# A change to a kernel

A Trainium2 kernel in Tile. Each change is traced through the code before it is run; then its result is given, and at the end why.

## The inputs

From the reference program:

~~~python
D_MODEL = 2048
BATCH = 1
SEQ = 256
DEPTH = 1
HEAD_DIM = 64
N_HEADS_SWA = 16
N_KV_SWA = 2
N_HEADS_FOX = 16
WINDOW = 128
BLOCK = 128
D_FF = 5632
CONV_WIDTH = 3
EPS = 1e-6
D_SWA = N_HEADS_SWA * HEAD_DIM
D_KV_SWA = N_KV_SWA * HEAD_DIM
D_FOX = N_HEADS_FOX * HEAD_DIM
D_MIX = D_SWA + D_FOX
D_IN = D_SWA + 2 * D_KV_SWA + 3 * D_FOX + N_HEADS_FOX
kernel_name = "hymba_swa_sink_fox_alibi_convffn"
_drawn_inputs = setup_inputs
def setup_inputs(seed: int = 0) -> dict:
    key = jax.random.key(seed)
    ks = jax.random.split(key, 17)
    f32 = jnp.float32
    nrm = lambda k, shape, s: jax.random.normal(k, shape, f32) * s
    gain = lambda k, n: 1.0 + 0.05 * jax.random.normal(k, (DEPTH, n), f32)
    return {
        "x": jax.random.normal(ks[0], (BATCH, SEQ, D_MODEL), f32),
        "pre_mix_g": gain(ks[1], D_MODEL),
        "w_in": nrm(ks[2], (DEPTH, D_MODEL, D_IN), D_MODEL ** -0.5),
        "b_forget": 2.0 + 0.5 * jax.random.normal(ks[3], (DEPTH, N_HEADS_FOX), f32),
        "sinks": nrm(ks[4], (DEPTH, N_HEADS_SWA), 1.0),
        "grp_swa_g": gain(ks[5], D_SWA),
        "grp_fox_g": gain(ks[6], D_FOX),
        "w_out": nrm(ks[7], (DEPTH, D_MIX, D_MODEL), D_MIX ** -0.5),
        "post_mix_g": gain(ks[8], D_MODEL),
        "pre_ffn_g": gain(ks[9], D_MODEL),
        "w_up": nrm(ks[10], (DEPTH, D_MODEL, 2 * D_FF), D_MODEL ** -0.5),
        "conv_w": nrm(ks[11], (DEPTH, CONV_WIDTH, 2 * D_FF), CONV_WIDTH ** -0.5),
        "conv_b": nrm(ks[12], (DEPTH, 2 * D_FF), 0.02),
        "w_down": nrm(ks[13], (DEPTH, D_FF, D_MODEL), D_FF ** -0.5),
        "post_ffn_g": gain(ks[14], D_MODEL),
    }
def setup_inputs(seed=0):
    import zlib
    import numpy as np
    out = dict(_drawn_inputs(seed))
    spreads = {}
    factors = {'conv_b': 3.541}
    for name, (base, spread) in spreads.items():
        noise = np.random.default_rng([zlib.crc32(name.encode()), seed]).standard_normal(out[name].shape)
        drawn = base * np.exp(spread * noise) if base else spread * noise
        out[name] = __import__('jax').numpy.asarray(drawn.astype(out[name].dtype))
    for name, factor in factors.items():
        out[name] = (out[name] * factor).astype(out[name].dtype)
    return out
~~~

## The kernel

This version passes the check below. Parts that the changes do not touch are left out, as marked.

~~~python
from contextlib import ExitStack
import concourse.bass as bass
import concourse.tile as tile
from concourse import mybir
from concourse._compat import with_exitstack
from concourse.masks import make_identity
F32 = mybir.dt.float32
F32R = mybir.dt.float32r
BF16 = mybir.dt.bfloat16
AF = mybir.ActivationFunctionType
ALU = mybir.AluOpType
AX = mybir.AxisListType
PSUM = bass.MemoryType.PSUM
DRAM = bass.MemoryType.DRAM
P = 128
S = 256
D = 2048
DFF = 5632
H = 16
KT = D // P
EPS = 1e-6
NEG = -1e30
FHALF = 22
# ... lines 24 to 32 stand in the diff
                 w_down, post_ffn_g, out):
    nc = tc.nc
    pe, act, dve, pool, sp = nc.tensor, nc.scalar, nc.vector, nc.gpsimd, nc.sync
    xf, of = x[0], out[0]
    w_in, w_out, w_up, w_down = w_in[0], w_out[0], w_up[0], w_down[0]
    conv_w = conv_w[0]
    const = ctx.enter_context(tc.tile_pool(name="const", bufs=1))
    main = ctx.enter_context(tc.tile_pool(name="main", bufs=1))
    wp = ctx.enter_context(tc.tile_pool(name="wp", bufs=4))
    small = ctx.enter_context(tc.tile_pool(name="small", bufs=4))
    ps = ctx.enter_context(tc.tile_pool(name="ps", bufs=1, space=PSUM))
    ctx.enter_context(tc.manual_schedule(engines={mybir.EngineType.PE}))
    def bank(tag="acc"):
        return ps.tile([P, 512], F32, tag=tag, bufs=4, name="bank_" + tag)
    now, todo = [0], {}
    def tick():
        now[0] += 1
# ... lines 50 to 53 left out
    UNIT = 1024
    WB = 5
    def w_load(src, a, c, pin=False):
        raw = wp.tile([P, UNIT], F32, tag="raw", bufs=5, name="raw")
        i = sp.dma_start(raw[:, :a * c].rearrange("p (a c) -> p a c", a=a), src)
        if pin:
            tc.keep_in_program_order(i)
        return raw, a, c
    LOW = 56
    def w_parts(n, keep=None, still=False):
        if keep and keep[0] is None:
            return keep[1]
        if keep:
            return [keep[0].tile([P, UNIT], F32R, tag="h" + x, bufs=keep[1], name="w" + x)[:, :n]
                    for x in ("hi", "lo")]
        hi = wp.tile([P, UNIT], F32R, tag="whi", bufs=WB, name="whi")
        lo = wp.tile([P, UNIT + 128], F32R, tag="wlo", bufs=WB, name="wlo")
        c = LOW if still else 0
        return [hi[:, :n], lo[:, c:c + n]]
    def w_high(unit, keep=None, still=False):
        raw, a, c = unit
        n = a * c
        hi, lo = w_parts(n, keep, still)
        act.copy(hi, raw[:, :n])
        def low():
            dve.tensor_tensor(lo, raw[:, :n], hi.bitcast(F32), op=ALU.subtract)
        return [x.rearrange("p (a c) -> p a c", a=a) for x in (hi, lo)], low
    def w_split(unit, pin=False, keep=None, begun=None, between=None, still=False):
        raw, a, c = unit
        n = a * c
        hi, lo = begun or w_parts(n, keep, still)
        for i in range(2 if between else 1):
            cs = slice(i * 512, i * 512 + 512) if between else slice(0, n)
            if i:
                between()
            if not between or i:
                i1 = act.copy(hi[:, cs], raw[:, cs])
                if pin:
                    tc.keep_in_program_order(i1)
            i2 = dve.tensor_tensor(lo[:, cs], raw[:, cs], hi[:, cs].bitcast(F32), op=ALU.subtract)
            if pin:
                tc.keep_in_program_order(i2)
        return [x.rearrange("p (a c) -> p a c", a=a) for x in (hi, lo)]
    def w_unit(src, a, c, keep=None):
        return w_split(w_load(src, a, c), keep=keep)
    def w_rows(w, k0, a, c0, c):
        return w[k0 * P:(k0 + a) * P, c0:c0 + c].rearrange("(a p) c -> p a c", p=P)
# ... lines 101 to 106 left out
    const.tile([P, 120], F32, tag="room", name="room_c")
    small.tile([P, 112], F32, tag="room", bufs=1, name="room_s")
    gpre = const.tile([16, P], F32, tag="gpre", name="gpre")
    act.dma_start(gpre, pre_mix_g.rearrange("o (a p) -> (o a) p", p=P))
    x_in = main.tile([P, 2, D], F32, tag="x", name="x_in")
    xv = xf.rearrange("(t p) c -> p t c", p=P)
    first = [[], []]
    head = wp.tile([P, UNIT], F32, tag="raw", bufs=5, name="raw")
    for i in range(2):
        cs = slice(i * 256, (i + 1) * 256)
        tc.keep_in_program_order(sp.dma_start(x_in[:, :, cs], xv[:, :, cs]))
        tc.keep_in_program_order(
            sp.dma_start(head[:, i * 512:(i + 1) * 512].rearrange("p (a c) -> p a c", a=2),
                         w_rows(w_in, i * 2, 2, 1024, 256)))
    first[0].append((head, 4, 256))
    first[1].append(w_load(w_rows(w_in, 0, 4, 0, 256), 4, 256, True))
    def first_load(c):
        cs = slice(c * 512, (c + 1) * 512)
        tc.keep_in_program_order(sp.dma_start(x_in[:, :, cs], xv[:, :, cs]))
        for i, c0 in enumerate((1024, 0)):
            first[i].append(w_load(w_rows(w_in, c * 4, 4, c0, 256), 4, 256, True))
# ... lines 128 to 146 left out
    hT = main.tile([P, KT, 512], F32R, tag="hT", name="hT")
    def to_T(srcs, t0, n, g0, pin=False):
        for part in range(2):
            for kt, tb in srcs:
                hi = hT[:, kt, t0:t0 + n]
                gk = gcol[:, g0 + kt:g0 + kt + 1]
                if part == 0:
                    i = act.activation(hi, tb, AF.Copy, scale=gk)
                else:
                    i = dve.scalar_tensor_tensor(hT[:, kt, 256 + t0:256 + t0 + n], tb, gk,
                                                 hi.bitcast(F32), op0=ALU.mult, op1=ALU.subtract)
                if pin:
                    tc.keep_in_program_order(i)
# ... lines 160 to 163 left out
    def row_of(dgs, bk):
        for t, dg in enumerate(dgs):
            pe.matmul(bk[:, t * P:(t + 1) * P], ones, dg, start=True, stop=True)
        return bk[:, 0:256]
    def unit_T(parts, u, banks, ticks=True, halves=False):
        hi, lo = parts
        def high(a):
            kt = u * 4 + a
            for m, b in enumerate(banks):
                pe.matmul(b, hi[:, a, m * P:(m + 1) * P], hT[:, kt, :], start=(kt == 0),
                          stop=(kt == KT - 1))
        def low(a):
            for m, b in enumerate(banks):
                pe.matmul(b[:, 256:512], lo[:, a, m * P:(m + 1) * P],
# ... lines 178 to 191 left out
    def proj_T(w, c0, banks):
        for v in (0, 2):
            parts = [w_split(w_load(w_rows(w, u * 4, 4, c0, 256), 4, 256), still=True)
                     for u in (v, v + 1)]
            steps = [(u, a) for u in range(2) for a in range(4)]
            def high(u, a):
                kt = (v + u) * 4 + a
                for m, b in enumerate(banks):
                    pe.matmul(b, parts[u][0][:, a, m * P:(m + 1) * P], hT[:, kt, :],
                              start=(kt == 0), stop=(kt == KT - 1))
            def low(u, a):
                for m, b in enumerate(banks):
                    pe.matmul(b[:, 256:512], parts[u][1][:, a, m * P:(m + 1) * P],
                              hT[:, (v + u) * 4 + a, 0:256], start=False, stop=False)
            for n, (u, a) in enumerate(steps[:-1]):
# ... lines 207 to 209 left out
            for n, (u, a) in enumerate(steps):
# ... lines 211 to 215 left out
    def proj_T4(w, c0, banks, begun=None):
        parts = {}
        def get(*us):
            for u in us:
                parts[u] = w_split(w_load(w_rows(w, u * 4, 4, c0, 256), 4, 256), still=True)
        def high(kt):
            u, a = divmod(kt, 4)
            for m, b in enumerate(banks):
                pe.matmul(b, parts[u][0][:, a, m * P:(m + 1) * P], hT[:, kt, :],
                          start=(kt == 0), stop=(kt == KT - 1))
        def low(kt):
            u, a = divmod(kt, 4)
            for m, b in enumerate(banks):
# ... lines 229 to 243 left out
    def mm3(b, lhs, t, hi, lo, cols, first, last):
        h, l = lhs[:, t * P:(t + 1) * P], lhs[:, 256 + t * P:256 + (t + 1) * P]
        for i, (a, r) in enumerate(((h, hi), (h, lo), (l, hi))):
            pe.matmul(b, a, r[:, cols], start=(first and i == 0), stop=(last and i == 2))
    def split(hi, lo, src):
        act.copy(hi, src)
        dve.tensor_tensor(lo, src, hi.bitcast(F32), op=ALU.subtract)
    with tc.tile_pool(name="mixp", bufs=1) as mp:
        oT = [mp.tile([P, 512], F32R, tag="oT", bufs=16, name=f"oT{j}") for j in range(16)]
        sqs = mp.tile([P, 2, S], F32, tag="sqs", name="sqs")
        att = tc.tile_pool(name="att", bufs=1)
# ... lines 255 to 257 left out
        def x_part(c, k2s, tag="att"):
            srcs = []
            for k2 in k2s:
                for j in range(2):
                    if tag == "acc" or j == 0:
                        tb = bank(tag)
                    kt = c * 4 + k2 * 2 + j
                    for t in range(2):
                        pe.transpose(tb[:, j * 256 + t * P:j * 256 + (t + 1) * P],
                                     x_in[:, t, kt * P:(kt + 1) * P], ident)
                    srcs.append((kt, tb[:, j * 256:(j + 1) * 256]))
            to_T(srcs, 0, 256, 0, True)
        squares = [(c, t) for c in range(4) for t in range(2)]
        def x_square(n):
            for _ in range(n):
                c, t = squares.pop(0)
                tc.keep_in_program_order(
                    act.activation(junk, x_in[:, t, c * 512:(c + 1) * 512], AF.Square,
                                   accum_out=sqx[t][:, c:c + 1]))
        scrs = [main.tile([P, D], F32, tag=f"y{i}", name=f"scr{i}") for i in range(2)]
# ... lines 278 to 288 left out
        begun = w_parts(UNIT, still=True)
        tc.keep_in_program_order(dve.tensor_copy(begun[0][:, 0:512], head[:, 0:512]))
# ... lines 291 to 319 left out
        sp.dma_start(gst[0:16, :], pre_ffn_g.rearrange("o (a p) -> (o a) p", p=P))
        sp.dma_start(gst[16:24, :], grp_swa_g.rearrange("o (a p) -> (o a) p", p=P))
        sp.dma_start(gst[24:32, :], grp_fox_g.rearrange("o (a p) -> (o a) p", p=P))
        bfb = const.tile([P, H], F32, tag="bfb", name="bfb")
        sp.dma_start(bfb, b_forget[0].partition_broadcast(P))
        snk = const.tile([P, H], F32, tag="snk", name="snk")
        sp.dma_start(snk, sinks[0].partition_broadcast(P))
# ... lines 327 to 344 left out
        vpb = main.tile([P, 2, 8, 2, 2, 64], F32R, tag="x", name="vpb")
# ... lines 346 to 349 left out
        c_dram = tc.dram_tile([H, S], F32, name="c_dram")
# ... lines 351 to 367 left out
        def attend(j, q, ki, values, table, h0, sink, at, shared=False):
# ... lines 369 to 371 left out
            def scores():
# ... lines 373 to 375 left out
                for n, (a, b) in enumerate(passes):
                    for e, r in enumerate(halves):
                        pe.matmul(sb[e][:, 0:256], a[r, P:256], b[r, :], start=(n == 0),
                                  stop=(n == 2))
                for e, r in enumerate(halves):
                    pe.matmul(sb[e][:, 256:512].rearrange("p (i c) -> p i c", i=2), qh[r, 0:P],
                              keys[r, ki:ki + NK + 1:NK, 0:P], start=True, stop=False)
                for e, r in enumerate(halves):
                    pe.matmul(sb[e][:, 256:384], ql[r, 0:P], kh[r, 0:P], start=False, stop=True)
                nm = small.tile([P, 2, 2], F32, tag="nm", name="nm")
                for t, cs in tiles:
                    for e in range(2):
                        if t == 0:
                            dve.tensor_tensor(p[:, e, cs], sb[e][:, 384:512], p[:, e, cs],
                                              op=ALU.add)
                        dve.tensor_tensor_reduce(
                            p[:, e, cs], sb[e][:, cs], p[:, e, cs], -1.0,
# ... lines 393 to 400 left out
                for t, cs in tiles:
                    for e in range(2):
                        act.activation(p[:, e, cs], p[:, e, cs], AF.Exp, bias=nm[:, t, e:e + 1],
# ... lines 404 to 407 left out
                for t, cs in tiles:
                    for e in range(2):
                        dve.tensor_scalar(p[:, e, cs], p[:, e, cs], rs[:, t, e:e + 1], None,
                                          op0=ALU.mult)
            def transposes():
# ... lines 413 to 416 left out
                for e in range(2):
                    pb = bank("att")
                    for i, c in enumerate((256, 0, P)):
                        pe.transpose(pb[:, i * P:(i + 1) * P], p[:, e, c:c + P], ident)
                    split(st["h"][:, e, :], st["l"][:, e, :], pb[:, :384])
            def weighted():
# ... lines 423 to 425 left out
                first, second = slice(0, 256), slice(256, 384)
                if shared:
                    for n, p in enumerate((ph, pl)):
                        pe.matmul(ov, values(0), p[:, :, first], start=(n == 0), stop=False)
                    for n, p in enumerate((ph, pl)):
                        pe.matmul(ov[:, :, P:256], values(1), p[:, :, second], start=False,
# ... lines 432 to 435 left out
                    for e, r in enumerate(halves):
# ... lines 437 to 440 left out
                for e, r in enumerate(halves):
# ... lines 442 to 446 left out
                    pe.matmul(ov[:, :, P:256], values(e, 1), p[:, :, second], start=False,
# ... lines 448 to 452 left out
            def pv():
                if shared:
                    sq = ap.tile([P, 256], F32, tag="sqo", bufs=1, name="sqo")
                for r, o in weighted():
# ... lines 457 to 459 left out
                    hi, lo = oT[j][r, 0:256], oT[j][r, 256:512]
# ... lines 461 to 463 left out
                    dve.scalar_tensor_tensor(lo, o, g, hi.bitcast(F32), op0=ALU.mult,
# ... lines 465 to 487 left out
        def fox_pair(p, q, ki, at):
            def table(t):
                cb = ap.tile([P, 2, 256], F32, tag="cb", bufs=2, name="cb")
                sp.dma_start(cb.rearrange("p e k -> p (e k)"),
# ... lines 492 to 505 left out
        def kv_a():
# ... lines 507 to 509 left out
            sp.dma_start(ksw[64:128, :], k32[0:64, :])
            sp.dma_start(ksw[0:64, :], k32[64:128, :])
            for i, (e_src, o_src) in enumerate(((k32, ksw), (ksw, k32))):
                for r, src in zip(halves, (e_src, o_src)):
                    split(khi[i][r, :], klo[i][r, :], src[r, :])
# ... lines 515 to 533 left out
        for p0, npair, cols in ((0, 3, 384), (3, 3, 384), (6, 2, 272)):
            b2 = [bank(), bank()]
            c0 = 3328 + p0 * P
            per = 3 if cols == 272 else 2
            for k0 in range(0, KT, per):
                na = min(per, KT - k0)
                hi, lo = w_unit(w_rows(w_in, k0, na, c0, cols), na, cols)
                for a in range(na):
                    kt = k0 + a
                    for t, b in enumerate(b2):
                        mm3(b[:, :cols], hT[:, kt, :], t, hi[:, a, :], lo[:, a, :],
# ... lines 545 to 547 left out
            for t, b in enumerate(b2):
# ... lines 549 to 563 left out
        def cumsum():
# ... lines 565 to 569 left out
            sp.dma_start(c_dram, cT)
# ... lines 571 to 596 left out
        mix_sb = [main.tile([P, 2, D // 2], F32, tag=f"y{i}", name=f"mix_sb{i}")
# ... lines 598 to 600 left out
        def out_half(half, evac, chunks):
            for n in chunks:
                b2 = [bank(), bank()]
                for u in range(4):
                    hi, lo = w_unit(w_rows(w_out, half * 8 + u * 2, 2, n * 512, 512), 2, 512)
                    for a in range(2):
                        k = u * 2 + a
                        for t in range(2):
                            mm3(b2[t], oT[half * 8 + k], t, hi[:, a, :], lo[:, a, :],
                                slice(0, 512), k == 0, k == 7)
                        tick()
                for t, b in enumerate(b2):
# ... lines 613 to 620 left out
        sp.dma_start(gbc, post_mix_g[0].partition_broadcast(P))
        x_sb = main.tile([P, 2, D], F32, tag="x", name="x_sb")
        for t in range(2):
            sp.dma_start(x_sb[:, t, :], xf[t * P:(t + 1) * P, :])
        msq = [small.tile([P, 5], F32, tag=f"msq{t}", bufs=1, name=f"msq{t}") for t in range(2)]
        def evac_b(t, n, b, h=None):
            i, cs = (n, slice(0, 512)) if h is None else (4 if h else n,
                                                          slice(h * 256, h * 256 + 256))
            m = mix[t][n][:, cs]
            dve.scalar_tensor_tensor(m, b[:, cs], rstd_b[t], m, op0=ALU.mult, op1=ALU.add)
            act.activation(junk[:, cs], m, AF.Square, accum_out=msq[t][:, i:i + 1])
            pool.tensor_tensor(m, m, gbc[:, n * 512:(n + 1) * 512][:, cs], op=ALU.mult)
        out_half(1, evac_b, range(2))
        hT2 = main.tile([P, KT, 512], F32R, tag="hT", name="hT2")
        hT = hT2
        x_dram = tc.dram_tile([S, D], F32, name="x_dram")
# ... lines 637 to 645 left out
        def turn(t, n):
            tb = bank("att")
            for j in range(4):
                c = n * 512 + j * P
                pe.transpose(tb[:, j * P:(j + 1) * P], x_sb[:, t, c:c + P], ident)
            kts = [(n * 4 + j, tb[:, j * P:(j + 1) * P]) for j in range(4)]
# ... lines 652 to 666 left out
        def out_cols(n, t, cs):
            b = bank()
            for k, hi, lo in kept[n]:
                mm3(b[:, cs], oT[8 + k], t, hi, lo, cs, k == 0, k == 7)
            return b
        order = tc.manual_schedule(engines={mybir.EngineType.Activation, mybir.EngineType.DVE,
                                            mybir.EngineType.Pool})
        order.__enter__()
# ... lines 675 to 677 left out
        for n in (2, 3):
            for u in range(4):
                raw = w_load(w_rows(w_out, 8 + u * 2, 2, n * 512, 512), 2, 512)
                (hi, lo), low = w_high(raw, (hp, 4) if n == 2 else None)
                low()
                kept[n] += [(u * 2 + a, hi[:, a, :], lo[:, a, :]) for a in range(2)]
# ... lines 684 to 688 left out
        def gate_unit(u):
            (hi, lo), low = w_high(w_load(w_rows(w_up, u * 4, 4, 0, 256), 4, 256),
                                       still=True)
            gate.extend((hi[:, i, :], lo[:, i, :]) for i in range(4))
# ... lines 693 to 700 left out
        turns = [turn(0, 0), turn(0, 1)]
        for high, _ in turns:
# ... lines 703 to 705 left out
        for _, low in turns:
# ... lines 707 to 709 left out
        turns = [turn(0, 2), turn(0, 3)]
        for high, _ in turns:
            high()
        turns[0][1]()
        evac_b(1, 2, out_cols(2, 1, slice(256, 512)), 1)
        turns[1][1]()
# ... lines 716 to 719 left out
    with tc.tile_pool(name="ffn", bufs=1) as fp:
        cst = fp.tile([88, 4, P], F32, tag="cst", name="cst")
        for k in range(3):
            act.dma_start(cst[:, k, :], conv_w[k].rearrange("(a p) -> a p", p=P))
        act.dma_start(cst[:, 3, :], conv_b[0].rearrange("(a p) -> a p", p=P))
        cw = fp.tile([P, 4, 88], F32, tag="cw", name="cw")
        rowf = fp.tile([P, 256], F32, tag="rowf", name="rowf")
        def ffn_tables():
            for t in range(2):
                st2 = small.tile([P, 1], F32, tag="st", name="st_x")
                dve.tensor_reduce(st2, sq2[t], axis=AX.X, op=ALU.add)
                dffn.append(diag_of(rstd_of(st2, D, f"rffn{t}")))
            def rows():
                cbk = bank("att")
                for k in range(4):
                    pe.transpose(cbk[:, k * 88:(k + 1) * 88], cst[:, k, :], ident[:88, :88])
                dve.tensor_copy(cw.rearrange("p k c -> p (k c)"), cbk[:, :352])
                dve.tensor_copy(rowf, row_of(dffn, bank("att")))
            return rows
        NU = 4
# ... lines 740 to 753 stand in the diff
            return r[-1]
        conv_room()
        y_half = {}
        def y_at(t, c0, c1):
            h = c0 // UNIT
            if h not in y_half:
                y_half[h] = main.tile([P, 2, D // 2], F32, tag=f"y{h}", name=f"y_sb{h}")
            return y_half[h][:, t, c0 - h * UNIT:c1 - h * UNIT]
        def conv(b, ch, dst_tag):
            u = ubuf[cnt[0] % NU]
            cnt[0] += 1
            c = from_ring("cs")
            act.copy(c, b[:, 256:512])
            dve.tensor_tensor(u[:, 2:258], b[:, 0:256], c, op=ALU.add)
            pool.tensor_tensor(u[:, 2:258], u[:, 2:258], rowf, op=ALU.mult)
            y = from_ring(dst_tag)
# ... lines 770 to 776 left out
        def first_gate():
            banks = [bank(), bank()]
            def one(t, u):
# ... lines 780 to 787 left out
                for lower, kt in steps:
                    hi, lo = gate[kt]
                    for m, b in enumerate(banks):
                        ms = slice(m * P, (m + 1) * P)
                        if lower:
                            pe.matmul(b[:, 256 + ls.start:256 + ls.stop], lo[:, ms],
# ... lines 794 to 817 left out
        def token_sums(y0, y1, into=None, park=None):
            s = fp.tile([P, 4, P], F32, tag="cst", name="s")
            a11, a21 = y0[:, 0:P], y0[:, P:256]
            a12, a22 = y1[:, 0:P], y1[:, P:256]
            dve.tensor_tensor(s[:, 0, :], a21, a22, op=ALU.add)
            dve.tensor_tensor(s[:, 2, :], a11, a21, op=ALU.subtract)
            dve.tensor_tensor(s[:, 1, :], s[:, 0, :], a11, op=ALU.subtract)
            dve.tensor_tensor(s[:, 3, :], a12, s[:, 1, :], op=ALU.subtract)
            s = s.rearrange("p k c -> p (k c)")
            if park is not None:
                tc.keep_in_program_order(sp.dma_start(park, s))
            else:
                split(into[:, 0:512], into[:, 512:UNIT], s)
        def product(b, lh, ll, rhs, cols, first, last, to=None):
            hi, lo = rhs
            for i, (a, r) in enumerate(((lh, hi), (lh, lo), (ll, hi))):
                pe.matmul(b[:, to] if to else b, a, r[:, cols], start=(first and i == 0),
                          stop=(last and i == 2))
# ... lines 836 to 842 stand in the diff
            def parts(src, n, into=None):
                hi, lo = into or w_parts(n)
                i1 = act.copy(hi, src)
                i2 = dve.tensor_tensor(lo, src, hi.bitcast(F32), op=ALU.subtract)
                tail[0] = i2.ins
                if beside and not fast:
                    for i in (i1, i2):
                        tc.keep_in_program_order(i)
                return hi, lo
            def weight_sums(ra, rb):
                t13, t24 = tb[:, 0, :], tb[:, 1, :]
                dve.tensor_tensor(t13[:, left], ra[:, right], ra[:, left], op=ALU.subtract)
                dve.tensor_tensor(t13[:, right], rb[:, right], ra[:, right],
                                  op=ALU.subtract)
                f13 = parts(t13, UNIT)
                dve.tensor_tensor(t24[:, left], rb[:, right], t13[:, left],
                                  op=ALU.subtract)
                dve.tensor_tensor(t24[:, right], rb[:, left], t24[:, left],
                                  op=ALU.subtract)
                f24 = parts(t24, UNIT)
                return f13, f24, parts(rb, UNIT)
            m1, m5, m7, m6 = early
            p2, p3, p4, p22 = late
            blocks = ((p2, 0, left), (p3, 0, right), (p4, 1, left), (p22, 1, right))
            started, held, tail = set(), [], [None]
            def first(bk):
                new = id(bk) not in started
                started.add(id(bk))
                return new
            for place, u in enumerate(order):
                k = 2 * u
                if place in before:
# ... lines 875 to 888 stand in the diff
                    r13, r42 = (load(parked[u][:, i * UNIT:(i + 1) * UNIT]) for i in range(2))
                    rb = load(w_rows(w_down, k00 + k + 1, 1, c0, UNIT))
                else:
                    ra, rb = (load(w_rows(w_down, k00 + k + a, 1, c0, UNIT)) for a in range(2))
                if u in sums_at:
                    at = sums_at[u]
                    end = u == fast[-1]
                    def s_of(j):
                        return at[:, j * P:(j + 1) * P], at[:, 512 + j * P:512 + (j + 1) * P]
                    ahead = tail[0]
                    b11 = parts(ra[:, left], 512)
                    with tc.issue_after(ahead) if ahead else ExitStack():
                        if u in parked:
                            f13, f42, b2 = (parts(r, UNIT) for r in (r13, r42, rb))
                            f2, f4 = (f42, right), (f42, left)
                        else:
                            f13, f24, b2 = weight_sums(ra, rb)
                            f2, f4 = (f24, left), (f24, right)
                    product(m1, *of(k, 0), b11, left, first(m1), end)
# ... lines 908 to 910 left out
                    product(p4, *of(k + 1, 1), *f4, first(p4), False)
                    product(p2, *of(k + 1, 0), b2, left, first(p2), False)
# ... lines 913 to 920 left out
                b = [parts(r, UNIT) for r in (ra, rb)]
                if u in order[-hold:]:
                    held += [(k + a, b[a]) for a in range(2)]
                    continue
                for a in range(2):
                    for bk, t, cols in blocks:
                        product(bk, *of(k + a, t), b[a], cols, first(bk),
                                hold > 1 and bk is p22 and u == order[-hold - 1] and a == 1)
            if hold > 1:
                add_early()
            def block(i, bk=None, cols=None):
                b, t, c = blocks[i]
                for n, (k, w) in enumerate(held):
                    product(bk or b, *of(k, t), w, cols or c, bk is not None and n == 0,
                            n == len(held) - 1, cols and slice(cols.start - 512, cols.stop - 512))
            return block
        def split_ahead(src):
            raw, a, c = w_load(src, 4, 256)
            hi, lo = w_parts(UNIT, still=True)
            i1 = act.copy(hi, raw)
            i2 = dve.tensor_tensor(lo, raw, hi.bitcast(F32), op=ALU.subtract)
            for i in (i1, i2):
# ... lines 943 to 973 stand in the diff
            G = [fp.tile([P, 512], F32R, tag="G", bufs=FHALF, name=f"G{j}") for j in range(FHALF)]
            sums = more = None
            if half:
                conv_room()
# ... lines 978 to 984 stand in the diff
                    bv = [bank(), bank()]
                    proj_T4(w_up, DFF + c0, bv)
                    begun, behind = split_ahead(w_rows(w_up, 0, 4, c0 + 256, 256))
                else:
                    bg = [bank("att"), bank("att")] if alt else [bank(), bank()]
                    proj_T4(w_up, c0, bg, begun)
                    begun = behind = None
                gates, ys = [], []
                with ExitStack() as queue:
                    for i in behind or ():
                        queue.enter_context(tc.issue_after(i.ins))
                    for m in range(2):
# ... lines 997 to 1004 stand in the diff
                for m in range(2):
                    y = conv(bv[m], 44 + c0 // P + m, "yv")
                    dve.tensor_tensor(y, y, gates[m], op=ALU.mult)
                    gt = G[g * 2 + m]
                    split(gt[:, 0:256], gt[:, 256:512], y)
                    ys.append(y)
                if g in FAST:
                    if sums is None:
                        sums = main.tile([P, len(FAST), UNIT], F32R, tag="x", name="sums")
                    token_sums(*ys, sums[:, FAST.index(g), :])
                if half == 0 and g in MORE:
# ... lines 1016 to 1031 stand in the diff
                i = loads[0] % 8
                loads[0] += 1
                to = spare[i - 5] if i > 4 else wp.tile([P, UNIT], F32, tag="raw", bufs=5,
                                                        name="raw")
                dst = to[:, :c]
                sp.dma_start(dst.rearrange("p (a c) -> p a c", a=1) if len(src.shape) == 3
                             else dst, src)
# ... lines 1039 to 1054 stand in the diff
                    m1, m5, m7, m6 = early
                    if half == 0:
                        act.copy(y_of(0, 0), m1)
                        dve.tensor_tensor(y_of(0, 1), m6, y_of(0, 0), op=ALU.add)
                        dve.tensor_tensor(y_of(1, 0), m7, y_of(0, 1), op=ALU.add)
                        dve.tensor_tensor(y_of(0, 1), m5, y_of(0, 1), op=ALU.add)
                        dve.tensor_tensor(y_of(1, 1), m5, y_of(1, 0), op=ALU.add)
                        return
                    if final:
                        return
                    s = fp.tile([P, 512], F32, tag="cst", name="s")
                    act.copy(s, m1)
                    dve.tensor_tensor(y_of(0, 0), s, y_of(0, 0), op=ALU.add)
                    dve.tensor_tensor(s, m6, s, op=ALU.add)
                    dve.tensor_tensor(y_of(0, 1), s, y_of(0, 1), op=ALU.add)
                    dve.tensor_tensor(y_of(0, 1), m5, y_of(0, 1), op=ALU.add)
                    dve.tensor_tensor(s, m7, s, op=ALU.add)
# ... lines 1072 to 1074 left out
                final = half and n
                rest = None
                if final:
                    sp.dma_start(gb_lo, post_ffn_g[0, 0:UNIT].partition_broadcast(P))
                def beside(step):
                    def put(out, a, b, op=ALU.add):
                        tc.keep_in_program_order(dve.tensor_tensor(out, a, b, op=op))
                    m1, m5, m7, m6 = early
                    if step == 0:
                        early_gain(0, 0, put)
                        early_gain(0, 1, put)
                    if step == 1:
                        beside.s = fp.tile([P, 512], F32, tag="cst", name="s")
                        tc.keep_in_program_order(act.copy(beside.s, m1))
                    if step == 2:
                        s = beside.s
                        put(y_of(0, 0), m1, y_of(0, 0))
                        put(s, m6, s)
                        put(y_of(0, 1), s, y_of(0, 1))
                        put(s, m7, s)
                        put(y_of(0, 1), m5, y_of(0, 1))
                        put(y_of(1, 0), s, y_of(1, 0))
                        put(s, m5, s)
                        put(y_of(1, 1), s, y_of(1, 1))
                def early_gain(t, c, put):
# ... lines 1100 to 1120 stand in the diff
                                  add_early, HOLD if final else 1,
# ... lines 1122 to 1129 stand in the diff
                    add_late = lambda: dve.tensor_tensor(y_of(1, 1), late[3], y_of(1, 1),
                                                         op=ALU.add)
                    break
                for i in range(4):
                    block(i)
                    t, c = divmod(i, 2)
                    if half:
                        down(t, n + c, late[i])
                    else:
                        dve.tensor_tensor(y_of(t, c), late[i], y_of(t, c), op=ALU.add)
        ready = tb[:, 0, :].rearrange("p (c x) -> p c x", c=2)
        def gain(e, t, n, h=None, into=None):
            cs = slice(0, 512) if h is None else slice(h * 256, h * 256 + 256)
            ys = y_at(t, n * 512, (n + 1) * 512)[:, cs]
            e.tensor_tensor(ys if into is None else into, ys,
                            gbf[:, (n - 2) * 512:(n - 1) * 512][:, cs], op=ALU.mult)
        def before_last(t, n):
# ... lines 1147 to 1155 left out
        def finish(t, cs, r, q, y=None):
            ys = y_at(t, cs.start, cs.stop)
            dve.scalar_tensor_tensor(ys, ys if y is None else y, r,
                                     x_back[:, t, cs], op0=ALU.mult, op1=ALU.add)
            q.dma_start(of[t * P:(t + 1) * P, cs], ys)
# ... lines 1161 to 1163 left out
        x_back = main.tile([P, 2, D], F32, tag="x", name="x_back")
        for t in range(2):
            sp.dma_start(x_back[:, t, :], x_dram[t * P:(t + 1) * P, :])
        gbf = fp.tile([P, UNIT], F32, tag="gbc", name="gbc_ffn")
        sp.dma_start(gbf, post_ffn_g[0, UNIT:D].partition_broadcast(P))
# ... lines 1169 to 1181 left out
        finish(0, slice(0, 512), r0, sp)
        finish(0, slice(512, 1024), r0, sp)
        down(1, 2, late[2])
        finish(0, slice(1024, 1536), r0, sp, ready[:, 0, :])
        finish(0, slice(1536, D), r0, sp, ready[:, 1, :])
        last = fp.tile([P, 256], F32, tag="last", name="last")
# ... lines 1188 to 1194 left out
        block(3, b, slice(768, UNIT))
        ys = y_at(1, D - 256, D)
        dve.tensor_tensor(ys, b[:, 256:512], ys, op=ALU.add)
        ms = small.tile([P, 1], F32, tag="rv", name="ms")
        dve.tensor_tensor_reduce(junk[:, 0:256], ys, ys, 1.0 / D, v, ALU.mult, ALU.add, ms)
        r = root(ms)
        dve.tensor_tensor(last, ys, gbf[:, UNIT - 256:UNIT], op=ALU.mult)
        for i, n in enumerate((512, 512, 512, 256, 256)):
            c = (0, 512, 1024, 1536, 1792)[i]
            finish(1, slice(c, c + n), r, (sp, act)[i % 2], last if i == 4 else None)
_INS = ['x', 'pre_mix_g', 'w_in', 'b_forget', 'sinks', 'grp_swa_g', 'grp_fox_g', 'w_out',
        'post_mix_g', 'pre_ffn_g', 'w_up', 'conv_w', 'conv_b', 'w_down', 'post_ffn_g']
_OUTS = [((1, 256, 2048), 'float32')]
def kernel(**inputs):
# ... lines 1209 to 1219 left out
    for i, (shape, dtype) in enumerate(_OUTS):
# ... lines 1221 to 1227 left out
~~~

## The check

Each version is built for the chip and then run in the instruction-level simulator with its race detector on. The run must end, and the outputs must be finite and agree with the reference within bounds. A version can fail by a data race, a semaphore race, a deadlock, NaN or inf, wrong values, a read of memory that it has not written, or a refusal by the build. The simulator fills memory that was never written with NaN and refuses most reads of bytes that still belong to an earlier tile. Tile gives a tile its slot at its first write; tiles of one tag take their slots in the order in which the code first writes them, while other ready work may be reordered; a deadlock over slots is found when the kernel is built. The race detector takes semaphore waits and drains, with what follows from them, as order. Queue order serves between TensorE's matmuls and transposes, except in the row-tile case below; on another engine it does not order a compute instruction's write after an earlier compute instruction's read, whatever the distance. It also counts as data races, when nothing orders them, two engines on one PSUM bank and 32-partition quadrant, reads included; two matmuls from different row tiles of one tiling mode into one bank and quadrant; and two Pool instructions in which different Q7 cores both read or both write the same 16 partitions, the cores being counted from each operand's start partition. A wait on an engine's compute instruction covers its earlier compute instructions. Most reads of SBUF or PSUM bytes last written under another tensor's name are refused, padding included.

## Change 1, to the kernel above

~~~diff
--- before.py
+++ after.py
@@ -24,9 +24,24 @@
 HOLD = 3
 FAST = (0, 2, 4, 6)
 MORE = (7, 8)
-STAGES = {(0, 2): (0, 0, 2), (0, 3): (1, 0, 2), (0, 4): (0, 0, 6), (0, 6): (0, 0, 8),
-          (0, 7): (1, 0, 4), (0, 8): (0, 2, 7), (0, 10): (0, 2, 6), (1, 2): (1, 0, 6),
-          (1, 4): (1, 0, 8), (1, 6): (1, 2, 2), (1, 8): (1, 2, 4), (1, 10): (1, 2, 6)}
+STAGES = {(0, 2, 0): (0, 0, 2), (0, 3, 0): (0, 0, 4), (0, 3, 1): (0, 2, 8),
+          (0, 4, 0): (0, 0, 7), (0, 5, 0): (0, 0, 5), (0, 5, 1): (0, 2, 6),
+          (0, 6, 0): (0, 0, 8), (0, 7, 0): (0, 0, 6), (0, 7, 1): (1, 2, 7),
+          (0, 8, 0): (0, 2, 2), (0, 9, 0): (0, 2, 4), (0, 9, 1): (1, 2, 6),
+          (0, 10, 0): (0, 2, 7), (1, 1, 0): (1, 0, 2), (1, 2, 0): (1, 0, 4),
+          (1, 3, 0): (1, 0, 7), (1, 4, 0): (1, 0, 8), (1, 5, 0): (1, 0, 5),
+          (1, 6, 0): (1, 0, 6), (1, 7, 0): (1, 2, 0), (1, 8, 0): (1, 2, 2),
+          (1, 9, 0): (1, 2, 4), (1, 10, 0): (1, 2, 8)}
+IN_AT = (4, 4)
+FAR = (5,)
+ORDERS = {(0, 0): (1, 3, 0, 2, 4, 7, 5, 6, 8, 9, 10),
+          (0, 2): (1, 0, 3, 2, 5, 4, 7, 9, 8, 6, 10),
+          (1, 0): (1, 3, 0, 2, 4, 7, 6, 5, 8, 9, 10),
+          (1, 2): (1, 0, 2, 4, 8, 7, 6, 3, 5, 9, 10)}
+SEVEN = {(0, 0): (0, 2, 4, 5, 6, 7, 8),
+          (0, 2): (0, 2, 4, 5, 6, 7, 8),
+          (1, 0): (0, 2, 4, 5, 6, 7, 8),
+          (1, 2): (0, 2, 4, 6, 7, 8)}
 @with_exitstack
 def hybrid_layer(ctx: ExitStack, tc: tile.TileContext, x, pre_mix_g, w_in, b_forget, sinks,
                  grp_swa_g, grp_fox_g, w_out, post_mix_g, pre_ffn_g, w_up, conv_w, conv_b,
@@ -740,14 +755,16 @@
         ubuf, rings, cnt = [], {}, [0]
         ROOM = 4128
         def conv_room():
-            room = fp.tile([P, ROOM], F32, tag="room", name="room")
+            room = fp.tile([P, 3 * UNIT], F32, tag="room", name="room")
+            room_b = fp.tile([P, ROOM - 3 * UNIT], F32, tag="room_b", name="room_b")
             ubuf[:] = [room[:, i * 258:(i + 1) * 258] for i in range(NU)]
             for u in ubuf:
                 pool.memset(u[:, 0:2], 0.0)
             at = NU * 258
-            for tag, n in (("cs", 3), ("yg", 4), ("yv", 4)):
+            for tag, n in (("cs", 3), ("yg", 4)):
                 rings[tag] = [room[:, at + i * 256:at + (i + 1) * 256] for i in range(n)]
                 at += n * 256
+            rings["yv"] = [room_b[:, i * 256:(i + 1) * 256] for i in range(4)]
         def from_ring(tag):
             r = rings[tag]
             r.append(r.pop(0))
@@ -836,7 +853,7 @@
         def fast_pass(G, sums, order, k00, c0, load, tb, early, late, add_early, hold=1,
                       keep=None, beside=None, more=None, parked=(), before={}):
             left, right = slice(0, 512), slice(512, UNIT)
-            sums_at = {u: sums[:, i, :] for i, u in enumerate(FAST)} | (more or {})
+            sums_at = {u: sums[:, i, :] for i, u in enumerate(FAST)} | more
             fast = [u for u in order if u in sums_at]
             def of(k, t):
                 return G[k][:, t * P:(t + 1) * P], G[k][:, 256 + t * P:256 + (t + 1) * P]
@@ -875,14 +892,15 @@
                     before[place]()
                 if beside and u in order[-hold:]:
                     ks = [2 * v + a for v in order[-hold:] for a in range(2)]
-                    raws = [load(w_rows(w_down, k00 + j, 1, c0, UNIT)) for j in ks]
+                    turns = (0, 4, 1, 5, 2, 3)
+                    raws = {n: load(w_rows(w_down, k00 + ks[n], 1, c0, UNIT)) for n in turns}
                     ws = {}
-                    for n in (0, 4, 1, 5, 2, 3):
+                    for n in turns:
                         ws[n] = parts(raws[n], UNIT, keep[n - 4] if n > 3 else None)
                         if n == 2:
                             beside(1)
                     beside(2)
-                    held = [(j, ws[n]) for n, j in enumerate(ks)]
+                    held = [(ks[n], ws[n]) for n in turns]
                     break
                 if u in parked:
                     ra = load(w_rows(w_down, k00 + k, 1, c0, 512), 512)
@@ -943,31 +961,30 @@
                 tc.keep_in_program_order(i)
             return [x.rearrange("p (a c) -> p a c", a=a) for x in (hi, lo)], (i1, i2)
         extra = fp.tile([P, 2, UNIT], F32, tag="gbc", name="extra")
+        second = main.tile([P, 2, UNIT], F32, tag="y0", name="second")
+        rooms = (extra, second)
         parked = {key: tc.dram_tile([P, 2 * UNIT], F32, name="parked%d%d%d" % key)
                   for key in STAGES.values()}
-        tokens = [tc.dram_tile([P, 512], F32, name=f"tokens{u}") for u in MORE]
-        second = main.tile([P, 2, UNIT], F32, tag="y0", name="second")
-        def room_of(half, g):
-            return second if g % 2 else extra
-        def stage(half, g):
-            if (half, g) in STAGES:
-                of, n, u = STAGES[half, g]
+        tokens = {u: tc.dram_tile([P, 512], F32, name=f"tokens{u}") for u in MORE + FAR}
+        def stage(half, g, i=0):
+            if (half, g, i) in STAGES:
+                of, n, u = STAGES[half, g, i]
                 for a in range(2):
                     tc.keep_in_program_order(
-                        sp.dma_start(room_of(half, g)[:, a:a + 1, :],
+                        sp.dma_start(rooms[i][:, a:a + 1, :],
                                      w_rows(w_down, of * FHALF + 2 * u + a, 1, n * 512, UNIT)))
-        def stage_sums(half, g):
-            if (half, g) in STAGES:
-                (b11, b12), (b21, b22) = ([room_of(half, g)[:, a, 0:512],
-                                           room_of(half, g)[:, a, 512:UNIT]] for a in range(2))
+        def stage_sums(half, g, i=0):
+            if (half, g, i) in STAGES:
+                (b11, b12), (b21, b22) = ([rooms[i][:, a, 0:512],
+                                           rooms[i][:, a, 512:UNIT]] for a in range(2))
                 for o, x, y in ((b11, b12, b11), (b12, b22, b12), (b22, b22, b11),
                                 (b21, b21, b22)):
                     tc.keep_in_program_order(dve.tensor_tensor(o, x, y, op=ALU.subtract))
-        def park(half, g):
-            if (half, g) in STAGES:
+        def park(half, g, i=0):
+            if (half, g, i) in STAGES:
                 tc.keep_in_program_order(
-                    sp.dma_start(parked[STAGES[half, g]],
-                                 room_of(half, g).rearrange("p a c -> p (a c)")))
+                    act.dma_start(parked[STAGES[half, g, i]],
+                                  rooms[i].rearrange("p a c -> p (a c)")))
         begun = behind = None
         ysq = [small.tile([P, 5], F32, tag=f"ysq{t}", bufs=1, name=f"ysq{t}") for t in range(2)]
         for half in range(2):
@@ -978,7 +995,8 @@
             for g in range(FHALF // 2):
                 c0 = (half * (FHALF // 2) + g) * 256
                 alt = g % 2
-                stage_sums(half, g)
+                stage_sums(half, g, 0)
+                park(half, g, 0)
                 if half == 0 and g == 0:
                     bg = first_gate()
                     order.__exit__(None, None, None)
@@ -997,8 +1015,9 @@
                         y = conv(bg[m], c0 // P + m, "yg")
                         act.activation(y, y, AF.Gelu_apprx_tanh)
                         gates.append(y)
-                park(half, g)
-                stage(half, g + 1)
+                stage_sums(half, g, 1)
+                park(half, g, 1)
+                stage(half, g + 1, 1)
                 if half or g:
                     bv = [bank("att"), bank("att")] if alt else [bank(), bank()]
                     proj_T4(w_up, DFF + c0, bv)
@@ -1016,16 +1035,19 @@
                     if more is None:
                         more = main.tile([P, len(MORE), UNIT], F32R, tag="y1", name="more")
                     token_sums(*ys, more[:, MORE.index(g), :])
-                if half and g in MORE:
-                    token_sums(*ys, park=tokens[MORE.index(g)])
+                if g in FAR[:1] or half and g in tokens:
+                    token_sums(*ys, park=tokens[g])
+                stage(half, g + 1, 0)
             def down(t, n, b, h=None):
                 i, cs = (n, slice(0, 512)) if h is None else (n + h, slice(h * 256, h * 256 + 256))
                 ys = y_at(t, n * 512, (n + 1) * 512)[:, cs]
                 dve.tensor_tensor(ys, b[:, cs], ys, op=ALU.add)
                 act.activation(junk[:, cs], ys, AF.Square, accum_out=ysq[t][:, i:i + 1])
-            rest_room = fp.tile([P, ROOM], F32, tag="room", name="tb")
-            tb = rest_room[:, 0:3 * UNIT].rearrange("p (a c) -> p a c", a=3)
-            gb_lo = rest_room[:, 3 * UNIT:4 * UNIT]
+            tb = fp.tile([P, 3, UNIT], F32, tag="room", name="tb")
+            if half:
+                gb_lo = fp.tile([P, ROOM - 3 * UNIT], F32, tag="room_b", name="gb_lo")[:, :UNIT]
+            else:
+                far = fp.tile([P, ROOM - 3 * UNIT], F32R, tag="room_b", name="far")[:, :UNIT]
             spare = [extra[:, 0, :], extra[:, 1, :], tb[:, 2, :]]
             loads = [0]
             def load(src, c=UNIT):
@@ -1039,16 +1061,7 @@
                 return to
             for n in (0, 2):
                 early, late = ([bank(tag) for _ in range(4)] for tag in ("acc", "att"))
-                order = list(range(FHALF // 2))
-                if n == 0:
-                    if half == 0:
-                        order[:9] = [1, 3, 0, 2, 5, 4, 6, 7, 8]
-                    else:
-                        order[:9] = [1, 3, 0, 2, 5, 4, 7, 6, 8]
-                elif half == 0:
-                    order[:10] = [1, 0, 3, 2, 5, 4, 7, 9, 8, 6]
-                else:
-                    order[:9] = [1, 0, 2, 3, 4, 8, 6, 5, 7]
+                order = ORDERS[half, n]
                 def y_of(t, c):
                     return y_at(t, (n + c) * 512, (n + c + 1) * 512)
                 def add_early():
@@ -1100,21 +1113,28 @@
                     ys = y_at(t, c * 512, (c + 1) * 512)
                     put(ys, ys, gb_lo[:, c * 512:(c + 1) * 512], ALU.mult)
                 before = {}
-                if half and not n:
+                if n == 0 and half:
                     after = main.tile([P, 8, UNIT], F32R, tag="hT", name="after")
+                    put_in = [(u, after[:, 4 + i, 0:512], after[:, 4 + i, 512:UNIT])
+                              for i, u in enumerate(tokens)]
+                elif n == 0:
+                    put_in = [(u, far[:, 0:512], far[:, 512:UNIT]) for u in FAR[:1]]
+                if n == 0:
                     def tokens_in():
-                        for i in range(2):
-                            tc.keep_in_program_order(
-                                sp.dma_start(after[:, i, 0:512].bitcast(F32), tokens[i]))
+                        for u, hi, lo in put_in:
+                            tc.keep_in_program_order(sp.dma_start(lo.bitcast(F32), tokens[u]))
                     def tokens_split():
-                        for i in range(2):
-                            hi, lo = after[:, 4 + i, 0:512], after[:, 4 + i, 512:UNIT]
-                            src = after[:, i, 0:512].bitcast(F32)
+                        for u, hi, lo in put_in:
+                            src = lo.bitcast(F32)
                             tc.keep_in_program_order(act.copy(hi, src))
                             tc.keep_in_program_order(
                                 dve.tensor_tensor(lo, src, hi.bitcast(F32), op=ALU.subtract))
-                    before = {4: tokens_in, 5: tokens_split}
-                    more = after[:, 4:6, :]
+                    before = {IN_AT[half]: tokens_in, IN_AT[half] + 1: tokens_split}
+                if half:
+                    added = {u: after[:, 4 + i, :] for i, u in enumerate(tokens)}
+                else:
+                    added = {u: more[:, i, :] for i, u in enumerate(MORE)} | {FAR[0]: far}
+                added = {u: s for u, s in added.items() if u in SEVEN[half, n]}
                 if final:
                     rest = after[:, 0:4, :].rearrange("p (a i) c -> p a i c", a=2)
                 block = fast_pass(G, sums, order, half * FHALF, n * 512, load, tb, early, late,
@@ -1122,8 +1142,7 @@
                                   [[rest[:, a, i, :] for i in range(2)]
                                    for a in range(2)] if final else None,
                                   beside if final else None,
-                                  {u: more[:, i, :] for i, u in enumerate(MORE)
-                                   if u in order[:-HOLD] or not final},
+                                  added,
                                   {u: d for (h, m, u), d in parked.items()
                                    if (h, m) == (half, n)}, before)
                 if final:
~~~

### Trace

1. The hunks in order.
 - Constants: `STAGES` gains a room index in its key and grows to 23 entries; `IN_AT`, `FAR`, `ORDERS`, `SEVEN` are new.
 - `conv_room`: the 4128-word `room` splits into `room` (3072) and `room_b` (1056); ring `yv` moves to `room_b`.
 - `fast_pass`: `more` is now a required dict; the final pass loads and holds in the order 0,4,1,5,2,3.
 - Staging: `rooms = (extra, second)`, tags `gbc` and `y0`; `park` moves to the Activation queue; `tokens` is a dict for 7, 8, 5.
 - Group loop: room 0 is summed and parked at the top and refilled at the end; room 1 is handled in the middle.
 - Down part: `tb` takes tag `room`; `gb_lo` or `far` takes `room_b`; `before` now serves both halves, and `added` replaces `more`.

2. Do the rings fit? `ubuf` takes 4*258 = 1032, `cs` 768 (to 1800) and `yg` 1024 (to 2824), under 3072. `yv` takes 1024 of 1056. Bytes are 12288 + 4224 = 16512, exactly the old 4128*4, and both are multiples of 128. Space does not change.

3. Is each parked buffer written once and before its load? The 23 values of `STAGES` are all distinct. `(0,2,0)` is filled by `stage(half, g + 1, 0)` at the end of g=1, summed and parked at the top of g=2. `(0,3,1)` is filled in g=2 by `stage(half, g + 1, 1)` and parked in the middle of g=3. A middle trip, g=5, parks room 0 at the top as `(0,0,5)` and room 1 later as `(0,2,6)`. The last of half 1, `(1,10,0)`, is staged at the end of g=9. The first there, `(1,1,0)`, is staged at the end of g=0. No key has g=0, where no stage call would precede it. Every buffer has its writer.

4. Can the slots of the rooms clash? Room 1 appears only in half 0, last at g=9, so `second` is finished before `y_sb0` needs tag `y0` in the down part. `extra` serves as spare load room in half 0 and is refilled from half 1, g=0. It stays one tile, so the tracked overlap orders the refill after the splits that read it. `gbf` takes `gbc` only after the passes.

5. Does moving `park` to another issuing queue lose an order? The Trainium skill's DMA page says that only the full completion count orders dependent DMAs, never the queue. The stage DMA, the DVE sums, the Activation-issued DMA and the later SP loads all access tracked tiles (`rooms[i]`, `parked[...]`), so each edge gets its semaphore wait. Program order cannot close a cycle either: the kept Activation DMA needs only the kept DVE sums just above it, and those need a stage written in an earlier group.

6. Algebra of the staged sums: b11 becomes b12-b11, b12 becomes b22-b12, b22 becomes b22-b11, b21 becomes b21-b22. `weight_sums` makes the same four, with t24 left equal to b22 and t24 right equal to b21. That matches `f2, f4 = (f42, right), (f42, left)`.

7. Walk of the passes.
 - (0,0): fast units are 0,2,4,7,5,6,8, and all but 0 are parked; 0 takes `weight_sums`.
 - (0,2): parked 2,4,6,7,8; units 0 and 5 take `weight_sums`.
 - (1,0): parked 2,4,5,6,7,8, with 0 computed.
 - (1,2): all six (0,2,4,8,7,6) are parked; the held ones are 5,9,10, and 5 is absent from `SEVEN`, so it is not in `sums_at`.

 Each order is a permutation of 0..10. No unit is parked without being fast. In the final pass `order[-hold - 1]` is 3, a plain unit, so the p22 stop in the plain branch is still reached.

8. Does unit 5 have its token sums in time? In half 0, g=5, `if g in FAR[:1]` calls `token_sums(..., park=tokens[5])`; 5 is in neither `FAST` nor `MORE`, so nothing else takes it. `tokens_in` runs at place 4 and `tokens_split` at place 5; unit 5 comes at place 6. In half 1 units 7, 6, 5, 8 are at places 5..8, and the split runs before place 5's products. The row indices of `put_in` and `added` both enumerate `tokens` (7,8,5 to rows 4,5,6), and `after` has 8 rows with 0..3 left for `rest`.

9. The in-place split: DMA fills `lo.bitcast(F32)`, `act.copy(hi, src)` reads it, and `dve.tensor_tensor(lo, src, hi.bitcast(F32), ...)` overwrites it. Could DVE overwrite while Activation still reads? DVE reads `hi`, so it waits for that copy to complete. DVE's own input and output coincide exactly, with no shifted overlap, and `tensor_tensor` has no 2-port mode. PE reads `lo` only as written by DVE with float32r output.

10. `tokens[5]` is written, read and written again across the halves. The read into `far` is in half 0's n=0 pass, far before half 1, g=5; the DRAM tile's tracked WAR covers it.

11. Lifetime of `far`: its first write follows the last reads of `yv` by splits, token sums and the multiply. Its last read is unit 5 in (0,2). Half 1's `room_b` then takes the slot, then `gb_lo`, written only under `if final`. First writes are thus in code order. Neither ring use of `room_b` reads the 32 spare words, and `far` and `gb_lo` are cut at `UNIT`. The body of `conv` that first writes `y` is left out, but is not altered.

12. `more` on tag `y1` is read until unit 8 in (0,2), and `y_sb1` takes that tag. Its first write is in `add_early` or the later adds. `fast[-1]` is 6, at place 9, after unit 8 at place 8, so no PE read of `more` waits on that write. The line that calls `add_early` for hold 1 is left out.

13. Final hold: `raws` makes six loads in the same order as they are split, over an eight-place rotation. `held` pairs `ks[n]` with `ws[n]`; `keep[n - 4]` takes n=4,5 only, and four splits remain in five `whi` slots. Start and stop in `block` go by position, so the permuted sum is complete. Rounding changes slightly.

14. Precision: one more unit per pass takes the seven-product form, with three float32r terms per product, so the added error is of float32 order.

15. Weighing: no certain fault was met. The riskiest new access is `far` in `room_b`, filled and split in place. It is closed by `dve.tensor_tensor(lo, src, hi.bitcast(F32), ...)`, which depends on the Activation copy, and by place 5 preceding place 6. The remaining risk is a slot or order cycle from the kept DMAs in left-out lines, then accuracy. The forecast is a pass.

Verdict before the run: it passes the check (chance of passing: 80 in 100).

### Result

The version passed the check.

## Why change 1 passed

A near version read memory that it had not written, or went out of bounds:

~~~text
RuntimeError: Attempt to read data for sbuf tensor after_9972 (id: 1329) accessed memory that's potentially conflicting with
  - hT2_3651 (line 647, id: 506)
~~~

From that version to this one (the hunks that bear on the fault; 7 others are left out):

~~~diff
--- before.py
+++ after.py
@@ -25,20 +25,22 @@
 FAST = (0, 2, 4, 6)
 MORE = (7, 8)
-STAGES = {(0, 1): (0, 0, 2), (0, 2): (0, 0, 5), (0, 3): (0, 0, 6),
-          (0, 4): (0, 0, 8), (0, 5): (0, 0, 7), (0, 6): (0, 2, 2),
-          (0, 7): (0, 2, 4), (0, 8): (0, 2, 7), (0, 9): (0, 2, 8),
-          (0, 10): (0, 2, 6), (1, 1): (1, 0, 2), (1, 2): (1, 0, 4),
-          (1, 3): (1, 0, 7), (1, 4): (1, 0, 6), (1, 5): (1, 0, 8),
-          (1, 6): (1, 2, 2), (1, 7): (1, 2, 4), (1, 8): (1, 2, 8),
-          (1, 9): (1, 2, 7), (1, 10): (1, 2, 6)}
+STAGES = {(0, 2, 0): (0, 0, 2), (0, 3, 0): (0, 0, 4), (0, 3, 1): (0, 2, 8),
+          (0, 4, 0): (0, 0, 7), (0, 5, 0): (0, 0, 5), (0, 5, 1): (0, 2, 6),
+          (0, 6, 0): (0, 0, 8), (0, 7, 0): (0, 0, 6), (0, 7, 1): (1, 2, 7),
+          (0, 8, 0): (0, 2, 2), (0, 9, 0): (0, 2, 4), (0, 9, 1): (1, 2, 6),
+          (0, 10, 0): (0, 2, 7), (1, 1, 0): (1, 0, 2), (1, 2, 0): (1, 0, 4),
+          (1, 3, 0): (1, 0, 7), (1, 4, 0): (1, 0, 8), (1, 5, 0): (1, 0, 5),
+          (1, 6, 0): (1, 0, 6), (1, 7, 0): (1, 2, 0), (1, 8, 0): (1, 2, 2),
+          (1, 9, 0): (1, 2, 4), (1, 10, 0): (1, 2, 8)}
+IN_AT = (4, 4)
 FAR = (5,)
-ORDERS = {(0, 0): (1, 3, 0, 2, 5, 4, 7, 6, 8, 9, 10),
+ORDERS = {(0, 0): (1, 3, 0, 2, 4, 7, 5, 6, 8, 9, 10),
           (0, 2): (1, 0, 3, 2, 5, 4, 7, 9, 8, 6, 10),
-          (1, 0): (1, 3, 0, 2, 5, 4, 7, 6, 8, 9, 10),
-          (1, 2): (1, 0, 2, 3, 4, 8, 7, 6, 5, 9, 10)}
+          (1, 0): (1, 3, 0, 2, 4, 7, 6, 5, 8, 9, 10),
+          (1, 2): (1, 0, 2, 4, 8, 7, 6, 3, 5, 9, 10)}
 SEVEN = {(0, 0): (0, 2, 4, 5, 6, 7, 8),
-          (0, 2): (0, 2, 4, 7, 8, 6),
+          (0, 2): (0, 2, 4, 5, 6, 7, 8),
           (1, 0): (0, 2, 4, 5, 6, 7, 8),
-          (1, 2): (0, 2, 4, 8, 7, 6)}
+          (1, 2): (0, 2, 4, 6, 7, 8)}
 @with_exitstack
 def hybrid_layer(ctx: ExitStack, tc: tile.TileContext, x, pre_mix_g, w_in, b_forget, sinks,
@@ -1106,24 +1114,25 @@
                     put(ys, ys, gb_lo[:, c * 512:(c + 1) * 512], ALU.mult)
                 before = {}
-                if half and not n:
+                if n == 0 and half:
                     after = main.tile([P, 8, UNIT], F32R, tag="hT", name="after")
-                    later_sums = [u for u in tokens if u in SEVEN[1, 0] + SEVEN[1, 2]]
+                    put_in = [(u, after[:, 4 + i, 0:512], after[:, 4 + i, 512:UNIT])
+                              for i, u in enumerate(tokens)]
+                elif n == 0:
+                    put_in = [(u, far[:, 0:512], far[:, 512:UNIT]) for u in FAR[:1]]
+                if n == 0:
                     def tokens_in():
-                        for i, u in enumerate(later_sums):
-                            tc.keep_in_program_order(
-                                sp.dma_start(after[:, i, 0:512].bitcast(F32), tokens[u]))
+                        for u, hi, lo in put_in:
+                            tc.keep_in_program_order(sp.dma_start(lo.bitcast(F32), tokens[u]))
                     def tokens_split():
-                        for i in range(len(later_sums)):
-                            hi, lo = after[:, 4 + i, 0:512], after[:, 4 + i, 512:UNIT]
-                            src = after[:, i, 0:512].bitcast(F32)
+                        for u, hi, lo in put_in:
+                            src = lo.bitcast(F32)
                             tc.keep_in_program_order(act.copy(hi, src))
                             tc.keep_in_program_order(
                                 dve.tensor_tensor(lo, src, hi.bitcast(F32), op=ALU.subtract))
-                    before = {4: tokens_in, 5: tokens_split}
+                    before = {IN_AT[half]: tokens_in, IN_AT[half] + 1: tokens_split}
                 if half:
-                    added = {u: after[:, 4 + i, :] for i, u in enumerate(later_sums)}
+                    added = {u: after[:, 4 + i, :] for i, u in enumerate(tokens)}
                 else:
-                    added = {u: more[:, i, :] for i, u in enumerate(MORE)}
-                    added |= {u: far[:, i, :] for i, u in enumerate(FAR) if n == 0}
+                    added = {u: more[:, i, :] for i, u in enumerate(MORE)} | {FAR[0]: far}
                 added = {u: s for u, s in added.items() if u in SEVEN[half, n]}
                 if final:
~~~

The easiest place to break is unit 5 in half 1. Its token sums are read from `after` as a high and a low part, and that pair is complete there only once `tokens_split` has run. The pass calls `before[place]()` ahead of each unit's products.

In the near version `before = {4: tokens_in, 5: tokens_split}` met `(1, 0): (1, 3, 0, 2, 5, 4, 7, 6, 8, 9, 10)`. Unit 5 stood at place 4 and was in `SEVEN`. `later_sums` was 7, 8, 5, so unit 5's matmuls read row 6, before the split at place 5 wrote it. `after` takes tag `hT`, so those bytes were still `hT2`'s. The message names exactly these two tensors; the row and unit are likely, since it names neither.

Here `(1, 0): (1, 3, 0, 2, 4, 7, 6, 5, 8, 9, 10)` with `IN_AT = (4, 4)` puts the split at place 5, ahead of units 7 (place 5), 5 (place 7) and 8 (place 8). In half 0's first pass, unit 5 is at place 6, after the same split into `far`; the second pass reads `far` as already split. The deciding rule, from the check's statement and the message, is that, for most reads of SBUF or PSUM, the bytes must have been last written under the reading tensor's own name.

On a chip. No chip run of this version is shown, and a pass in the simulator leaves that open.

The trace in hindsight. The forecast was right. Step 8 decided it: it set the split's place against the places of units 7, 5 and 8 in half 1 and of unit 5 in half 0, the very distance the near version lacked. Recounts agree: 23 stages, 16512 bytes, row 6 for unit 5, seven fast units in three passes and six in the last. Step 15 ranked `far` as riskiest, while the near run broke at `after`. The pass settles, for the checker, the doubts about slot or order cycles and about accuracy. Steps 11 and 12 touched left-out lines, the body of `conv` and the call of `add_early`, and said so.

To carry over. When a change reorders units or adds one whose operand is filled by a hook at a fixed place, find each such unit's place in every order and check that the hook writing its row runs no later.
